# A change to a kernel

A Trainium2 kernel in Tile for eight cores. Each change is traced through the code before it is run; then its result is given, and at the end why.

## The inputs

From the reference program:

~~~python
D_MODEL = 1024
BATCH = 1
SEQ = 256
DEPTH = 2
HEAD_DIM = 64
N_BRANCH = 4
BRANCH_WIDTH = D_MODEL // N_BRANCH
N_META = 16
BLOCK = 128
N_FRONT_PAD = BLOCK - N_META
SB_HEADS = BRANCH_WIDTH // HEAD_DIM
GLA_HEADS = BRANCH_WIDTH // HEAD_DIM
GLA_DK = HEAD_DIM // 2
GLA_DV = HEAD_DIM
GLA_LOW_RANK = 16
GLA_GATE_NORMALIZER = 16.0
ML_HEADS = BRANCH_WIDTH // HEAD_DIM
ML_DH = HEAD_DIM
CONV_WIDTH = 4
RET_HEADS = BRANCH_WIDTH // HEAD_DIM
RET_DH = HEAD_DIM
D_FF = -(-8 * D_MODEL // (3 * 256)) * 256
ROPE_BASE = 10000.0
NORM_EPS = 1e-6
IN_SPLIT_SIZES = (
    BRANCH_WIDTH, BRANCH_WIDTH, BRANCH_WIDTH,
    GLA_HEADS * GLA_DK, GLA_HEADS * GLA_DK, GLA_HEADS * GLA_DV,
    GLA_HEADS * GLA_DV, GLA_LOW_RANK,
    2 * BRANCH_WIDTH, BRANCH_WIDTH, ML_HEADS, ML_HEADS, BRANCH_WIDTH,
    BRANCH_WIDTH, BRANCH_WIDTH, BRANCH_WIDTH, BRANCH_WIDTH,
    N_BRANCH * D_MODEL,
)
IN_WIDTH = sum(IN_SPLIT_SIZES)
kernel_name = "hybrid_sb_gla_mlstm_retnet_block"
def setup_float32(seed: int = 0) -> dict:
    key = jax.random.key(0)
    ks = jax.random.split(key, 24)
    def nrm(k, shape, scale):
        return jax.random.normal(k, shape, F32) * scale
    def gain(k, shape):
        return 1.0 + 0.02 * jax.random.normal(k, shape, F32)
    return {
        'x': nrm(ks[0], (BATCH, SEQ, D_MODEL), 1.0),
        'meta_tokens': nrm(ks[1], (N_META, D_MODEL), 1.0),
        'norm_mix_pre': gain(ks[2], (DEPTH, D_MODEL)),
        'norm_mix_post': gain(ks[3], (DEPTH, D_MODEL)),
        'norm_ffn_pre': gain(ks[4], (DEPTH, D_MODEL)),
        'norm_ffn_post': gain(ks[5], (DEPTH, D_MODEL)),
        'w_in': nrm(ks[6], (DEPTH, D_MODEL, IN_WIDTH), D_MODEL ** -0.5),
        'gla_w_gate_up': nrm(ks[7], (DEPTH, GLA_LOW_RANK, GLA_HEADS * GLA_DK), GLA_LOW_RANK ** -0.5),
        'gla_b_gate': nrm(ks[8], (DEPTH, GLA_HEADS * GLA_DK), 0.1),
        'gla_norm': gain(ks[9], (DEPTH, GLA_HEADS * GLA_DV)),
        'ml_conv': nrm(ks[10], (DEPTH, CONV_WIDTH, 2 * BRANCH_WIDTH), CONV_WIDTH ** -0.5),
        'ml_b_i': nrm(ks[11], (DEPTH, ML_HEADS), 0.1),
        'ml_b_f': jnp.linspace(3.0, 6.0, ML_HEADS, dtype=F32)[None, :] + nrm(ks[12], (DEPTH, ML_HEADS), 0.1),
        'ml_norm': gain(ks[13], (DEPTH, BRANCH_WIDTH)),
        'ret_norm': gain(ks[14], (DEPTH, BRANCH_WIDTH)),
        'w_branch': nrm(ks[15], (DEPTH, N_BRANCH, BRANCH_WIDTH, D_MODEL), BRANCH_WIDTH ** -0.5),
        'b_merge': nrm(ks[16], (DEPTH, N_BRANCH, D_MODEL), 0.1),
        'w_out': nrm(ks[17], (DEPTH, D_MODEL, D_MODEL), D_MODEL ** -0.5),
        'ffn_w_gate': nrm(ks[18], (DEPTH, D_MODEL, D_FF), D_MODEL ** -0.5),
        'ffn_w_up': nrm(ks[19], (DEPTH, D_MODEL, D_FF), D_MODEL ** -0.5),
        'ffn_w_down': nrm(ks[20], (DEPTH, D_FF, D_MODEL), D_FF ** -0.5),
    }
def setup_float32(seed=0):
    import zlib
    import numpy as np
    out = dict(_drawn_inputs(seed))
    spreads = {}
    factors = {'norm_ffn_post': 2.962,
     'gla_norm': 16.744,
     'ml_b_i': 64.0,
     'ml_norm': 18.404,
     'ret_norm': 18.164}
    for name, (base, spread) in spreads.items():
        noise = np.random.default_rng([zlib.crc32(name.encode()), seed]).standard_normal(out[name].shape)
        drawn = base * np.exp(spread * noise) if base else spread * noise
        out[name] = __import__('jax').numpy.asarray(drawn.astype(out[name].dtype))
    for name, factor in factors.items():
        out[name] = (out[name] * factor).astype(out[name].dtype)
    return out
def setup_inputs():
    return {k: jnp.asarray(v).astype(jnp.bfloat16) for k, v in setup_float32(0).items()}
~~~

## The kernel

This version passes the check below. Parts that the changes do not touch are left out, as marked.

~~~python
import contextlib
import numpy as np
import ml_dtypes
from concourse import mybir
import concourse.bass as bass
BF = mybir.dt.bfloat16
F32 = mybir.dt.float32
A = mybir.ActivationFunctionType
O = mybir.AluOpType
ALL = ("core_a", "core_b", "hbm")
L = 2
GR = [slice(0, 3), slice(3, 6), slice(6, 8)]
T = 272
Q = 136
KCOLS = [(0, 136), (60, 136), (120, 136)]
SOFF = [0, 136, 212]
KSZ = [128, 128, 16]
NS = 228
NEG = -30000.0
C_ID, C_SA, C_SB, C_NU, C_MS, C_MI, C_II, C_P01, C_BD = 0, 128, 162, 196, 324, 552, 780, 908, 1136
C_W = 1264
CB_N = 1329
F_D, F_R = 0, 228
CF_N = 636
def _consts():
    cb = np.zeros((8, 128, CB_N), np.float32)
    cf = np.zeros((8, 128, CF_N), np.float32)
    j = np.arange(Q)
    k = np.arange(128)
    for c in range(8):
        h, half = c // 2, c % 2
        pos = j + 68 if half else np.where(j < 68, j, j + 136)
        gam = np.log1p(-np.exp2(-5.0 - h))
        cb[c, :, C_ID:C_ID + 128] = np.eye(128)
        cb[c, :, C_NU:C_NU + 128] = -(k[:, None] >= k[None, :]).astype(np.float32)
        for b in range(3):
            lo, hi = KCOLS[b]
            kp = (128 * b + k)[:, None]
            qp = pos[None, lo:hi]
            real = kp < T
            s = slice(SOFF[b], SOFF[b] + hi - lo)
            strict = (kp < qp) & real
            incl = (kp <= qp) & real
            cb[c, :, C_MS:C_MS + NS][:, s] = np.where(strict, 0, NEG)
            cb[c, :, C_MI:C_MI + NS][:, s] = np.where(incl, 0, NEG)
            cb[c, :, C_P01:C_P01 + NS][:, s] = incl
            cf[c, :, F_D:F_D + NS][:, s] = np.where(incl, np.exp(gam * np.maximum(qp - kp, 0)), 0) * 0.125
        own0 = 1.0 if c == 0 else 0.0
        cb[c, :34, C_SA:C_SA + 34] = np.eye(34) * own0
        cb[c, :34, C_SB:C_SB + 34] = np.eye(34) * (1 - own0)
        cb[c, :, C_II:C_II + 128] = np.where(k[:, None] < 64, k[:, None] == k[None, :] % 64, (k[:, None] - 32) % 64 == k[None, :] % 64)
        cb[c, :, C_BD:C_BD + 128] = (k[:, None] // 64 == k[None, :] // 64) / 64.0
        inv = 10000.0 ** (-np.arange(32) / 32.0)
        p = np.concatenate([np.arange(T), pos])
        ang = inv[:, None] * p[None, :]
        cs, sn = np.cos(ang), np.sin(ang)
        cf[c, :, F_R:F_R + 272] = np.concatenate([cs, cs, sn, -sn], 0)[:, :272]
        cf[c, :, F_R + 272:F_R + 408] = np.concatenate([cs, cs, -sn, sn], 0)[:, 272:]
        cb[c, 52 + h, C_W + 32] = 1.0
        cb[c, 48 + h, C_W + 64] = 1.0
    return cb.astype(ml_dtypes.bfloat16), cf
def input_shard_spec():
    return {
        "w_branch": (None, None, None, ALL),
        "b_merge": (None, None, ALL),
        "ffn_w_gate": (None, None, ALL),
        "ffn_w_up": (None, None, ALL),
        "ffn_w_down": (None, ALL, None),
    }
def kernel(tc, ins, outs):
    nc = tc.nc
    v, s, g, pe, sy = nc.vector, nc.scalar, nc.gpsimd, nc.tensor, nc.sync
    act = s.activation
    cbh, cfh = _consts()
    cbd = nc.inline_tensor(cbh, name="cb_tab")
    cfd = nc.inline_tensor(cfh, name="cf_tab")
    pid = nc.partition_id()
    h = pid // 2
    half = pid % 2
    why = "follows from the core index, which is 0 to 7"
    xoff = nc.s_assert_within(pid * 34 - ((pid + 7) // 8) * 16, 0, 222, skip_runtime_bounds_check_because=why)
    q0 = nc.s_assert_within(half * 68, 0, 68, skip_runtime_bounds_check_because=why)
    q1 = nc.s_assert_within(204 - q0, 136, 204, skip_runtime_bounds_check_because=why)
    G = [list(range(8))]
    W = 1056
    with tc.sbuf_pool(name="cst", bufs=1) as cp, tc.sbuf_pool(name="wk", bufs=1) as wk, \
            tc.psum_pool(name="ps", bufs=1) as pp:
        def ps(tag, bufs, dt=F32, n=512):
            return pp.tile([128, n], dt, tag=tag, bufs=bufs, name=tag)
        CB = cp.tile([128, CB_N], BF, name="CB")
        CF = cp.tile([128, CF_N], F32, name="CF")
        xa = cp.tile([34, 1024], BF, name="xa")
        xb = cp.tile([34, 1024], BF, name="xb")
        PA = cp.tile([16, 128], BF, name="PA")
        PT = cp.tile([80, 128], BF, name="PT")
        PC = cp.tile([128, 96], F32, name="PC")
        x, meta = ins["x"], ins["meta_tokens"]
        cb0 = cbd[:][bass.ds(pid, 1)].rearrange("o p f -> (o p) f")
        s.dma_start(out=xa[0:16], in_=meta[:, :])
        s.dma_start(out=xb[:], in_=x[0, bass.ds(xoff, 34), :])
        sy.dma_start(out=CB[:, 0:C_NU], in_=cb0[:, 0:C_NU])
        s.preload_act_table_set("natural_log_exp_and_others")
        sy.dma_start(out=xa[16:34], in_=x[0, 0:18, :])
        sy.dma_start(out=PA[:], in_=ins["norm_mix_pre"][:, :].rearrange("l (k c) -> (l k) c", c=128))
        g.memset(PT[:], 0.0)
        def gate_load(l):
            sy.dma_start(out=Wxs[l][48:56, :], in_=cb0[48:56, C_W:C_W + 65])
            sy.dma_start(out=Wxs[l][32:48, 0:32], in_=ins["gla_w_gate_up"][l, :, bass.ds(h * 32, 32)])
        def load_params():
            for i, nm in enumerate(["norm_mix_post", "norm_ffn_pre", "norm_ffn_post"]):
                sy.dma_start(out=PT[16 * i:16 * i + 16], in_=ins[nm][:, :].rearrange("l (k c) -> (l k) c", c=128))
            sy.dma_start(out=PT[48:56], in_=ins["b_merge"][:, :, :].rearrange("l n c -> (l n) c"))
        def load_params2():
            mc = ins["ml_conv"][:, :, :].rearrange("l j c -> (l j) c")
            g.dma_start(out=PT[56:64, 0:64], in_=mc[:, bass.ds(h * 64, 64)])
            g.dma_start(out=PT[56:64, 64:128], in_=mc[:, bass.ds(h * 64 + 256, 64)])
            g.dma_start(out=PT[68:70, 0:32], in_=ins["gla_b_gate"][:, bass.ds(h * 32, 32)])
            g.dma_start(out=PT[68:70, 32:33], in_=ins["ml_b_f"][:, bass.ds(h, 1)])
            g.dma_start(out=PT[68:70, 64:65], in_=ins["ml_b_i"][:, bass.ds(h, 1)])
            g.dma_start(out=PT[64:66, 0:64], in_=ins["gla_norm"][:, bass.ds(h * 64, 64)])
            g.dma_start(out=PT[64:66, 64:128], in_=ins["ml_norm"][:, bass.ds(h * 64, 64)])
            g.dma_start(out=PT[66:68, 0:64], in_=ins["ret_norm"][:, bass.ds(h * 64, 64)])
        win = ins["w_in"]
        wA, wM, wB, wO, wG, wU, wD = ([] for _ in range(7))
        Wxs = [cp.tile([64, 65], BF, name=f"Wx{l}") for l in range(L)]
        for l in range(L):
            wA.append(cp.tile([128, 8, W], BF, name=f"wA{l}"))
            wM.append(cp.tile([128, 8, 4, 128], BF, name=f"wM{l}"))
            wB.append(cp.tile([128, 2, 4, 128], BF, name=f"wB{l}"))
            wO.append([cp.tile([128, 8, 512], BF, name=f"wO{i}", tag=f"wO{i}", bufs=1) for i in range(2)])
            wG.append(cp.tile([128, 8, 352], BF, name=f"wG{l}"))
            wU.append(cp.tile([128, 8, 352], BF, name=f"wU{l}"))
            wD.append(cp.tile([128, 3, 1024], BF, name=f"wD{l}"))
        def attn_loads(l):
            w = wA[l]
            def ld(dst, n, src):
                sy.dma_start(out=w[:, :, dst:dst + n], in_=win[l, :, src].rearrange("(k p) c -> p k c", p=128))
            def hd(base, n=64):
                return bass.ds(h * n + base, n)
            out = [lambda a=a: ld(*a) for a in [
                (64, 64, hd(256)), (0, 32, hd(896, 32)), (32, 16, slice(1536, 1552)), (48, 8, slice(2320, 2328)),
                (256, 64, hd(1552)), (320, 64, hd(1808)), (576, 64, hd(0)), (512, 64, hd(3352)),
                (128, 64, hd(2840)), (640, 64, hd(2584)), (192, 32, hd(768, 32)), (384, 64, hd(1280)), (448, 64, hd(2328)),
                (800, 64, hd(512)), (864, 64, hd(1024)), (928, 64, hd(2064)), (992, 64, hd(3096))]]
            return out
        def merge_load(l, n):
            sy.dma_start(out=wM[l][:, :, n, :], in_=win[l, :, bass.ds(pid * 128 + 3608 + n * 1024, 128)].rearrange("(k p) c -> p k c", p=128))
        def branch_load(l):
            wb = ins["w_branch"]
            for n, (base, blk) in enumerate([(64, 1), (0, 0), (64, 0), (0, 1)]):
                sy.dma_start(out=wB[l][base:base + 64, blk], in_=wb[l, n].rearrange("(h d) c -> d h c", d=64))
        def out_load(l, i, parts=(0, 4), n=4):
            for k0 in parts:
                sy.dma_start(out=wO[l][i][:, k0:k0 + n], in_=ins["w_out"][l, k0 * 128:(k0 + n) * 128, i * 512:(i + 1) * 512].rearrange("(k p) c -> p k c", p=128))
        def ffn_load(l):
            for wt, nm in ((wG, "ffn_w_gate"), (wU, "ffn_w_up")):
                for k0 in (0, 4):
                    sy.dma_start(out=wt[l][:, k0:k0 + 4], in_=ins[nm][l, k0 * 128:(k0 + 4) * 128].rearrange("(k p) c -> p k c", p=128))
        def down_load(l):
            sy.dma_start(out=wD[l][:, 0:2], in_=ins["ffn_w_down"][l, 0:256].rearrange("(k p) c -> p k c", p=128))
            sy.dma_start(out=wD[l][0:96, 2], in_=ins["ffn_w_down"][l, 256:352])
        ones = cp.tile([128, 128], BF, name="ones")
        v.memset(ones[:], 1.0)
        onew = cp.tile([128, 256], BF, name="onew")
        v.memset(onew[:], 1.0)
        for l in range(L):
            v.memset(Wxs[l][32:64, :], 0.0)
            v.memset(wA[l][:, :, 56:64], 0.0)
        load_params2()
        la = attn_loads(0)
        cfc = cfd[:][bass.ds(pid, 1)].rearrange("o p f -> (o p) f")
        for i in range(8):
            la[i]()
            if i == 5:
                gate_load(0)
                load_params()
        sy.dma_start(out=CB[:, C_NU:C_P01], in_=cb0[:, C_NU:C_P01])
        for i in (8, 9, 10):
            la[i]()
        sy.dma_start(out=CF[:, F_R:CF_N], in_=cfc[:, F_R:CF_N])
        for i in (13, 14, 15, 16, 11, 12):
            la[i]()
        sy.dma_start(out=CB[:, C_P01:C_W], in_=cb0[:, C_P01:C_W])
        sy.dma_start(out=CF[:, 0:F_R], in_=cfc[:, 0:F_R])
        for n in (3, 2, 1, 0):
            merge_load(0, n)
        branch_load(0)
        out_load(0, 0, (0, 2, 4), 2)
        ident = CB[:, C_ID:C_ID + 128]
        negU = CB[:, C_NU:C_NU + 128]
        ms = CB[:, C_MS:C_MS + NS]
        mi = CB[:, C_MI:C_MI + NS]
        p01 = CB[:, C_P01:C_P01 + NS].bitcast(mybir.dt.int16)
        II = CB[:, C_II:C_II + 128]
        BD = CB[:, C_BD:C_BD + 128]
        Dret = CF[:, F_D:F_D + NS]
        RT = CF[:, F_R:F_R + 408]
        negones = cp.tile([128, 128], BF, name="negones")
        v.memset(negones[:], -1.0)
        onesm = cp.tile([128, 128], BF, name="onesm")
        v.memset(onesm[:], 1.0 / 1024)
        eps = cp.tile([128, 1], F32, name="eps")
        v.memset(eps[:], 1e-6)
        sbk = cp.tile([128, 384], BF, name="sbk")
        glk = cp.tile([32, 384], BF, name="glk")
        mlk = cp.tile([64, 384 + Q], BF, name="mlk")
        rtk = cp.tile([128, 384], BF, name="rtk")
        DK = cp.tile([65, 384], F32, name="DK")
        DQ = cp.tile([65, Q], F32, name="DQ")
        xr = cp.tile([128, 275], BF, name="xr")
        for t in (sbk, glk, rtk):
            v.memset(t[:, 272:384], 0.0)
        v.memset(mlk[:, 272:384], 0.0)
        v.memset(xr[:, 0:3], 0.0)
        v.memset(DK[:], 0.0)
        v.memset(DQ[:], 0.0)
        v.memset(DK[32:33, :], 1.0)
        v.memset(DQ[64:65, :], 1.0)
        Wcs = [cp.tile([128, 4, 128], BF, name=f"Wc{l}") for l in range(L)]
        identf = cp.tile([128, 128], F32, name="identf")
        g.tensor_copy(identf[:], ident)
        pgl = cp.tile([128, NS], BF, name="pgl")
        v.memset(pgl[:], 0.0)
        D2 = cp.tile([128, Q], F32, name="D2")
        v.memset(D2[:], 1.0)
        hn = [[cp.tile([128, 4, 272], BF, name=f"hn{l}{i}") for i in range(2)] for l in range(L)]
        fT = [[cp.tile([128, 4, 272], BF, name=f"fT{l}{i}") for i in range(2)] for l in range(L)]
        ya = [[cp.tile([128, 8, Q], BF, name=f"ya{l}{i}") for i in range(2)] for l in range(L)]
        ma = [cp.tile([128, 8, 34], BF, name=f"ma{l}") for l in range(L)]
        pa = [[cp.tile([128, 8, (c.stop - c.start) * 34], BF, name=f"pa{l}{i}") for i, c in enumerate(GR)] for l in range(L)]
        shared = [t[:] for t in hn[0] + hn[1] + fT[0] + fT[1] + ya[0] + ya[1] + ma + pa[0]]
        def warm(n, tag=("gt", 1)):
            t = ps(*tag)
            for _ in range(n):
                pe.matmul(t[:, 0:256], lhsT=ones[:], rhs=onew[:], start=True, stop=True)
        def col(i):
            return PC[:, i:i + 1]
        def gain(i, l):
            return PC[:, i * 16 + 8 * l:i * 16 + 8 * l + 8].unsqueeze(2).to_broadcast([128, 8, 34])
        with contextlib.ExitStack() as stk:
            stk.enter_context(tc.manual_schedule(engines={mybir.EngineType.PE, mybir.EngineType.SP}))
            cc = stk.enter_context(tc.collective(replica_groups=G, shared_outs=shared, sems=17))
            sems = list(cc.sems)
            def xchg(dst, src, **kw):
                sem = sems.pop(0)
                inc = cc.remote_dma_broadcast_einops(dst, src, remote_sem=sem, **kw)
                return sem, inc, dst
            def arrive(x3):
                cc.wait_inc(x3[0], x3[1], acquire=[x3[2]])
            hT = cp.tile([128, 8, 34], F32, name="hT")
# ... lines 251 to 254 left out
            for k in range(8):
                pe.matmul(hv[:, k, :], lhsT=xa[:, k * 128:(k + 1) * 128], rhs=CB[0:34, C_SA:C_SA + 34], start=True, stop=False)
                pe.matmul(hv[:, k, :], lhsT=xb[:, k * 128:(k + 1) * 128], rhs=CB[0:34, C_SB:C_SB + 34], start=False, stop=True)
            v.tensor_copy(hT[:], hv)
            pe.transpose(pt_ps[:, 0:16], PA[:, :], ident[0:16, 0:16])
            v.tensor_copy(PC[:, 0:16], pt_ps[:, 0:16])
            mhe = wk.tile([128, 34], F32, name="mhe")
            hg = wk.tile([128, 8, 34], F32, name="hg")
            def over_k(ap):
                return ap.unsqueeze(1).to_broadcast([128, 8, 34])
            def mean_mm(out, src):
                for k in range(8):
                    pe.matmul(out, lhsT=onesm[:], rhs=src[:, k], start=(k == 0), stop=(k == 7))
            def send(src, r, dst):
                x3s = []
                for i in range(2):
                    hb = wk.tile([128, 4, 34], BF, name=f"hb{i}")
                    v.tensor_tensor(hb[:], src[:, 4 * i:4 * i + 4], over_k(r)[:, 4 * i:4 * i + 4], O.mult)
                    x3 = xchg(dst[i][:].rearrange("p k (r f) -> p k r f", r=8), hb[:], repeat="R p k f -> S p k R f")
                    x3s.append((x3[0], x3[1], dst[i][:]))
                return x3s
            def mark(dst, src):
                g.tensor_copy(dst, src)
            def two_norms(parts, gi, l, gj, lj, dst):
                AE = mybir.EngineType
                two = tc.manual_schedule(engines={AE.PE, AE.DVE, AE.Activation, AE.Pool, AE.SP})
                two.__enter__()
                sq = wk.tile([128, 8, 34], BF, name="sq")
                pg = wk.tile([128, 8, 34], F32, name="pg")
                pgg = wk.tile([128, 8, 34], F32, name="pgg")
                cd = wk.tile([128, 8, 2, 34], BF, name="cd")
                hs2 = wk.tile([128, 8, 34], F32, name="hs2")
                se, u, xx, lt, r1 = (wk.tile([128, 34], F32, name=nm) for nm in ("se", "u", "xx", "lt", "r1"))
# ... lines 288 to 305 left out
                for k in range(8):
                    pe.matmul(m2v, lhsT=onesm[:], rhs=cd[:, k], start=(k == 0), stop=(k == 7))
                act(lt[:], mp[:, 0:34], A.Ln, bias=eps[:])
                act(se[:], lt[:], A.Exp, scale=0.5)
                v.scalar_tensor_tensor(u[:], mp[:, 0:34], 1e-6, mhe[:], O.add, O.mult)
                v.tensor_tensor(hs2[:], hg[:], over_k(se[:]), O.mult)
# ... lines 312 to 314 left out
                v.tensor_scalar(xx[:], xx[:], 1e-30, None, O.max)
                act(u[:], xx[:], A.Ln)
                act(u[:], u[:], A.Exp, scale=-0.5)
                for i in (0, 4):
                    v.tensor_tensor(hs2[:, i:i + 4], hs2[:, i:i + 4], pgg[:, i:i + 4], O.add)
                x3s = send(hs2, u[:], dst)
                act(r1[:], lt[:], A.Exp, scale=-0.5)
                act(lt[:], lt[:], A.Exp, scale=-1.0)
                v.tensor_tensor(pg[:], pg[:], over_k(r1[:]), O.mult)
                v.tensor_tensor(hT[:], hT[:], pg[:], O.add)
# ... lines 325 to 331 left out
            sq = wk.tile([128, 8, 34], BF, name="sq")
# ... lines 333 to 335 left out
            r0_ = wk.tile([128, 34], F32, name="r1")
            act(r0_[:], mp[:, 0:34], A.Ln, bias=eps[:])
            act(r0_[:], r0_[:], A.Exp, scale=-0.5)
            v.tensor_scalar(mhe[:], mp[:, 0:34], 1e-6, None, O.add)
            warm(13)
            for x3 in send(hg, r0_[:], hn[0]):
                arrive(x3)
            for l in range(L):
                w = wA[l]
                H = hn[l]
                Wx, Wc = Wxs[l], Wcs[l]
                bias = PC[:, 84 + l:85 + l]
                hq = wk.tile([128, 8, Q], BF, name="hq")
                for i in range(2):
                    v.tensor_copy(hq[:, 4 * i:4 * i + 4, 0:68], H[i][:, :, bass.ds(q0, 68)])
                    v.tensor_copy(hq[:, 4 * i:4 * i + 4, 68:136], H[i][:, :, bass.ds(q1, 68)])
                def projA(c0, n=128, t=None, ks=range(8)):
                    if t is None:
                        t = ps("pj", 3)
                    for k in ks:
                        pe.matmul(t[0:n, 0:272], lhsT=w[:, k, c0:c0 + n], rhs=H[k // 4][:, k % 4, :], start=(k == 0), stop=(k == 7))
                    return t
                def projB(t, o0, c0, n=128):
                    for k in range(8):
                        pe.matmul(t[0:n, o0:o0 + Q], lhsT=w[:, k, c0:c0 + n], rhs=hq[:, k, :], start=(k == 0), stop=(k == 7))
                def scores(t, kt, qt, base, n, first=True, last=True):
                    for b in range(3):
                        lo, hi = KCOLS[b]
                        pe.matmul(t[:, SOFF[b]:SOFF[b] + hi - lo], lhsT=kt[base:base + n, b * 128:(b + 1) * 128],
                                  rhs=qt[:, lo:hi], start=first, stop=(b == 2) if last is None else last)
                def pv(out, vt, c0, p):
                    for b in range(3):
                        lo, hi = KCOLS[b]
                        pe.matmul(out[:, lo:hi], lhsT=vt[0:KSZ[b], b, c0:c0 + 64],
                                  rhs=p[0:KSZ[b], SOFF[b]:SOFF[b] + hi - lo], start=(b == 0), stop=(b == 2))
                V = wk.tile([128, 3, 256], BF, name="V")
                def projV(b):
                    vp = ps("pj", 3)
                    n = KSZ[b]
                    for k in range(8):
                        pe.matmul(vp[0:n, 0:256], lhsT=H[k // 4][:, k % 4, 128 * b:128 * b + n], rhs=w[:, k, 800:1056], start=(k == 0), stop=(k == 7))
                    if b != 1:
                        act(V[0:n, b, :], vp[0:n, 0:256], A.Copy)
                    else:
                        v.tensor_copy(V[0:n, b, :], vp[0:n, 0:256])
                mg = wk.tile([128, 4, 272], F32, name="mg", bufs=1)
                def merge_mm(n, t=None, ks=range(8)):
                    if t is None:
                        t = ps("pj", 3)
                    for k in ks:
                        pe.matmul(t[:, 0:272], lhsT=wM[l][:, k, n, :], rhs=H[k // 4][:, k % 4, :], start=(k == 0), stop=(k == 7))
                    return t
                def merge_gate(n, t):
                    act(mg[:, n, :], t[:, 0:272], A.Sigmoid, bias=col(64 + 4 * l + n))
                g.tensor_copy(w[:, :, 704:736], w[:, :, 672:704])
                g.tensor_copy(w[:, :, 736:768], w[:, :, 640:672])
                AE = mybir.EngineType
                att = tc.manual_schedule(engines={AE.PE, AE.DVE, AE.Activation, AE.SP})
                att.__enter__()
                a1 = projA(0, ks=range(4))
                a3 = projA(256, ks=range(4))
                projA(0, t=a1, ks=range(4, 8))
                projA(256, t=a3, ks=range(4, 8))
                ch = wk.tile([64, 272], BF, name="ch")
                cl = wk.tile([64, 272], BF, name="cl")
                gk = wk.tile([32, 272], F32, name="gk")
                sbq = wk.tile([128, Q], BF, name="sbq")
                act(ch[32:56, :], a1[32:56, 0:272], A.Copy)
                act(xr[:, 3:275], a3[:, 0:272], A.Copy)
                if l:
                    gp = ps("gt", 1)
                    projB(gp, Q, 512)
                    act(sbq[64:128, :], gp[64:128, Q:2 * Q], A.Copy, scale=0.125)
                v.tensor_tensor(cl[32:56, :], a1[32:56, 0:272], ch[32:56, :], O.subtract)
                if l == 0:
                    pt2 = ps("po", 2, BF, 1024)
                    pe.transpose(pt2[:, 0:80], PT[:, :], ident[0:80, 0:80])
                    v.tensor_copy(PC[:, 16:96], pt2[:, 0:80])
                    g.tensor_tensor(hg[:], hT[:], gain(2, 0), O.mult)
                    for ll in range(L):
                        for j in range(4):
                            (v if ll == 0 else g).tensor_scalar(Wcs[ll][:, j, :], ident, col(72 + 4 * ll + j), None, O.mult)
                if l:
                    v.tensor_copy(sbk[64:128, 0:272], a1[64:128, 0:272])
                    v.tensor_copy(gk[:], a1[0:32, 0:272])
                else:
                    warm(2)
                gg = ps("po", 2)
                pe.matmul(gg[0:65, 0:272], lhsT=Wx[32:56, 0:65], rhs=ch[32:56, :], start=True, stop=False)
                pe.matmul(gg[0:65, 0:272], lhsT=Wx[32:56, 0:65], rhs=cl[32:56, :], start=False, stop=True)
                if l == 0:
                    warm(1)
                    gp = ps("gt", 1)
                    projB(gp, Q, 512)
                    act(sbq[64:128, :], gp[64:128, Q:2 * Q], A.Copy, scale=0.125)
                    v.tensor_copy(sbk[64:128, 0:272], a1[64:128, 0:272])
                    v.tensor_copy(gk[:], a1[0:32, 0:272])
                cv = ps("po", 2)
                for j in range(4):
                    pe.matmul(cv[:, 0:272], lhsT=Wc[:, j, :], rhs=xr[:, j:j + 272], start=(j == 0), stop=(j == 3))
                ssb = ps("sc", 2)
                pe.matmul(ssb[:, 0:NS], lhsT=ident, rhs=ms, start=True, stop=False)
                scores(ssb, sbk, sbq[64:128, :], 64, 64, False, None)
                ga = wk.tile([33, 272], F32, name="ga")
                act(ga[:], gg[0:33, 0:272], A.Abs, bias=bias[0:33])
                act(ga[:], ga[:], A.Exp, scale=-1.0)
                act(ga[:], ga[:], A.Ln, bias=1.0)
                gm = wk.tile([33, 272], F32, name="gm")
                v.tensor_scalar(gm[:], gg[0:33, 0:272], bias[0:33], 0.0, O.add, O.min)
                ct = wk.tile([128, 272], F32, name="ct")
                v.tensor_scalar(ct[:], cv[:, 0:272], -40.0, None, O.max)
                na = wk.tile([128, NS], F32, name="na")
                act(na[:], ssb[:, 0:NS], A.Abs)
                act(na[:], na[:], A.Exp, scale=-1.0)
                act(na[:], na[:], A.Ln, bias=1.0)
                act(ct[:], ct[:], A.Exp, scale=-1.0)
                act(ct[:], ct[:], A.Ln, bias=1.0)
                act(ct[:], ct[:], A.Exp, scale=-1.0)
                cum = wk.tile([33, 272], F32, name="cum")
                mr = wk.tile([64, 2, 272], F32, name="mr")
                mq = wk.tile([64, Q], F32, name="mq")
                cb2 = wk.tile([32, 2], F32, name="cb2")
                cq = wk.tile([32, Q], F32, name="cq")
                sp = wk.tile([128, NS], BF, name="sp")
                v.tensor_tensor_scan(cum[:], gm[:], ga[:], 0.0, O.add, O.subtract)
                v.scalar_tensor_tensor(DK[64:65, 0:272], gg[64:65, 0:272], bias[64:65], cum[32:33, :], O.add, O.subtract)
                v.scalar_tensor_tensor(sp[:], ssb[:, 0:NS], 0.0, na[:], O.max, O.add)
                v.tensor_tensor_scan(mr[32:33, 0, :], DK[64:65, 0:272], DK[64:65, 0:272], -1e30, O.max, O.max)
                g.tensor_scalar(cb2[:, 0:1], cum[0:32, 135:136], 1.0 / 16, None, O.mult)
                g.tensor_scalar(cb2[:, 1:2], cum[0:32, 135:136], -1.0 / 16, None, O.mult)
                for o, qq in ((0, q0), (68, q1)):
                    g.tensor_copy(cq[:, o:o + 68], cum[0:32, bass.ds(qq, 68)])
                for o, qq in ((0, q0), (68, q1)):
                    v.tensor_scalar(DQ[32:33, o:o + 68], mr[32:33, 0, bass.ds(qq, 68)], -1.0, None, O.mult)
                g.tensor_tensor(mr[32:33, 1, :], mr[32:33, 0, :], cum[32:33, :], O.add)
                for o, qq in ((0, q0), (68, q1)):
                    g.tensor_scalar(mq[32:33, o:o + 68], mr[32:33, 1, bass.ds(qq, 68)], -1.0, 40.0, O.mult, O.min)
                a2 = projA(128, 96)
                rq = ps("pj", 3)
                projB(rq, 0, 640)
                v.tensor_tensor(mlk[:, 0:272], cv[64:128, 0:272], ct[64:128, :], O.mult)
                for o, qq in ((0, q0), (68, q1)):
                    v.tensor_tensor(mlk[:, 384 + o:452 + o], cv[0:64, bass.ds(qq, 68)], ct[0:64, bass.ds(qq, 68)], O.mult)
                zk = wk.tile([128, 272], BF, name="zk")
                v.tensor_tensor(zk[0:64, :], a2[0:64, 0:272], RT[0:64, 0:272], O.mult)
                v.tensor_tensor(zk[64:128, :], a2[0:64, 0:272], RT[64:128, 0:272], O.mult)
                zq = wk.tile([128, Q], BF, name="zq")
                v.tensor_tensor(zq[:], rq[:, 0:Q], RT[:, 272:408], O.mult)
                gc = wk.tile([128, 2, Q], F32, name="gc")
                gc2 = gc[:].rearrange("p a b -> p (a b)")
                def branch_gates():
                    v.tensor_scalar(gc2, gp[:, 0:2 * Q], -40.0, None, O.max)
                    act(gc2, gc2, A.Exp, scale=-1.0)
                    act(gc2, gc2, A.Ln, bias=1.0)
                    act(gc2, gc2, A.Exp, scale=-1.0)
                if l:
                    projB(gp, 0, 384)
                for b in range(3):
                    lo, hi = KCOLS[b]
                    pe.matmul(ssb[:, SOFF[b]:SOFF[b] + hi - lo], lhsT=negU[0:KSZ[b], :],
                              rhs=sp[0:KSZ[b], SOFF[b]:SOFF[b] + hi - lo], start=False, stop=False, skip_group_check=True)
                    for b2 in range(b + 1, 3):
                        l2, h2 = KCOLS[b2]
                        pe.matmul(ssb[:, SOFF[b] + l2 - lo:SOFF[b] + h2 - lo], lhsT=negones[0:KSZ[b2], :],
                                  rhs=sp[0:KSZ[b2], SOFF[b2]:SOFF[b2] + h2 - l2], start=False, stop=False, skip_group_check=True)
                asb = wk.tile([128, NS], BF, name="asb")
                act(asb[:], ssb[:, 0:NS], A.Exp)
                kf = wk.tile([32, 272], F32, name="kf")
                act(kf[:], cum[0:32, :], A.Exp, scale=-1.0 / 16, bias=cb2[:, 0:1])
                act(cq[:], cq[:], A.Exp, scale=1.0 / 16, bias=cb2[:, 1:2])
                if l:
                    projV(0)
                else:
                    warm(3, ("pj", 3))
                dml = ps("sc", 2)
                pe.matmul(dml[:, 0:NS], lhsT=ident, rhs=mi, start=True, stop=False)
                for b in range(3):
                    lo, hi = KCOLS[b]
                    pe.matmul(dml[:, SOFF[b]:SOFF[b] + hi - lo], lhsT=DK[:, b * 128:(b + 1) * 128], rhs=DQ[:, lo:hi], start=False, stop=(b == 2))
                sml = ps("sc", 2)
                scores(sml, mlk, mlk[:, 384:384 + Q], 0, 64)
                kr = ps("po", 2)
                pe.matmul(kr[:, 0:272], lhsT=II, rhs=zk[:], start=True, stop=True)
                wml = wk.tile([128, NS], F32, name="wml")
                act(wml[:], dml[:, 0:NS], A.Exp)
                act(rtk[:, 0:272], kr[:, 0:272], A.Copy)
                glq = wk.tile([32, Q], BF, name="glq")
                v.tensor_tensor(glk[:, 0:272], gk[:], kf[:], O.mult)
                for o, qq in ((0, q0), (68, q1)):
                    v.scalar_tensor_tensor(glq[:, o:o + 68], a2[64:96, bass.ds(qq, 68)], 32.0 ** -0.5, cq[:, o:o + 68], O.mult, O.mult)
                pml = wk.tile([128, NS], BF, name="pml")
                v.scalar_tensor_tensor(pml[:], sml[:, 0:NS], 0.125, wml[:], O.mult, O.mult)
                if l:
                    branch_gates()
# ... lines 530 to 533 left out
                scores(sgl, glk, glq[:], 0, 32)
                v.copy_predicated(pgl[:], p01, sgl[:, 0:NS])
                srt = ps("sc", 2)
                scores(srt, rtk, zq[:], 0, 128)
                prt = wk.tile([128, NS], BF, name="prt")
                if l == 0:
                    projB(gp, 0, 384)
                v.tensor_tensor(prt[:], srt[:, 0:NS], Dret, O.mult)
                if l == 0:
                    branch_gates()
# ... lines 544 to 547 left out
                fl = wk.tile([128, Q], F32, name="fl")
                act(fl[64:128, :], pf[64:128, 0:Q], A.Exp, scale=2.0)
                gn0, gn1 = col(80 + l), col(82 + l)
                v.scalar_tensor_tensor(gc[0:64, 0, :], gp[0:64, 0:Q], gn0[0:64], gc[0:64, 0, :], O.mult, O.mult)
                v.tensor_scalar(gc[64:128, 0, :], gc[64:128, 0, :], gn0[64:128], None, O.mult)
                v.scalar_tensor_tensor(gc[0:64, 1, :], gp[0:64, Q:2 * Q], gn1[0:64], gc[0:64, 1, :], O.mult, O.mult)
                projV(2)
                t3 = merge_mm(3, None, range(3))
                ys = wk.tile([128, 2, Q], BF, name="ys")
                hs = wk.tile([128, 2, Q], BF, name="hs")
                hr = wk.tile([128, 2, Q], F32, name="hr")
                ad = wk.tile([128, Q], F32, name="ad")
# ... lines 560 to 577 left out
                v.scalar_tensor_tensor(hr[:, 0, :], D2[:], 1e-6, hp[:, 0:Q], O.mult, O.add)
                act(hr[:, 0, :], hr[:, 0, :], A.Ln)
                hp1 = ps("pj", 3)
                pe.matmul(hp1[0:64, 0:Q], lhsT=BD[0:64, 0:64], rhs=hs[0:64, 1, :], start=True, stop=True)
                v.tensor_tensor(gc[:, 0, :], gc[:, 0, :], pm[:, 0:Q], O.mult)
                act(hr[:, 0, :], hr[:, 0, :], A.Exp, scale=-0.5)
                act(hr[0:64, 1, :], hp1[0:64, 0:Q], A.Ln, bias=eps[0:64])
                act(hr[0:64, 1, :], hr[0:64, 1, :], A.Exp, scale=-0.5)
                v.tensor_tensor(gc[0:64, 1, :], gc[0:64, 1, :], pr[0:64, 0:Q], O.mult)
                x3s = [None, None]
# ... lines 588 to 605 left out
                prods = wk.tile([128, 4, 272], BF, name="prods", bufs=1)
# ... lines 607 to 625 left out
                mb = wk.tile([128, 8, 34], BF, name="mb")
                mbf = mb[:].rearrange("p a b -> p (a b)")
                for c in (slice(0, 136), slice(136, 272)):
                    v.tensor_tensor(prods[:, 3, c], ts[1][:, c], mg[:, 0, c], O.mult)
                    pe.matmul(msum[c.start // 136][:, 0:136], lhsT=ident, rhs=prods[:, 3, c], start=False, stop=True, skip_group_check=True)
                act(mbf[:, 0:136], msum[0][:, 0:136], A.Copy)
                v.tensor_copy(mbf[:, 136:272], msum[1][:, 0:136])
                arrive(xchg(ma[l][:], mb[:], rearrange="R p S f -> S p R f"))
# ... lines 634 to 636 left out
                def in_groups(ts):
                    return [t[:, 0:(c.stop - c.start) * 34].rearrange("p (k f) -> p k f", f=34) for t, c in zip(ts, GR)]
# ... lines 639 to 651 left out
                if l == L - 1:
                    stk.close()
                    stk.enter_context(tc.manual_schedule(engines={mybir.EngineType.PE, mybir.EngineType.SP}))
                    fin = [cp.tile([128, 8, 512], BF, name=f"fin{i}", tag=f"wO{i}", bufs=1)[0:34, :, 0:384] for i in range(2)]
                    fin.append(wA[0][0:34, :, 0:256])
                    cc = stk.enter_context(tc.collective(replica_groups=G, shared_outs=[t[:] for t in pa[l]] + fin, sems=6))
                    sems.extend(cc.sems)
                hid = wk.tile([128, 3, 272], BF, name="hid")
                r0 = 16 if l == L - 1 else 0
                rs = slice(r0, 272)
                ft = wk.tile([128, 3, 272], F32, name="ft", bufs=1)
                tgs = [ps("pj", 3) for _ in range(3)]
                def gate_mm(m, ks):
                    n = 128 if m < 2 else 96
                    for k in ks:
                        pe.matmul(tgs[m][0:n, rs], lhsT=wG[l][:, k, m * 128:m * 128 + n], rhs=fT[l][k // 4][:, k % 4, rs], start=(k == 0), stop=(k == 7))
                for m, ks in ((0, range(4)), (1, range(4)), (0, range(4, 8)), (1, range(4, 8)), (2, range(8))):
                    gate_mm(m, ks)
                for m in range(3):
# ... lines 671 to 673 left out
                    v.tensor_scalar(f, tg[0:n, rs], -40.0, None, O.max)
                    act(f, f, A.Exp, scale=-1.0)
                    act(f, f, A.Ln, bias=1.0)
                    act(f, f, A.Exp, scale=-1.0)
                    v.tensor_tensor(f, tg[0:n, rs], f, O.mult)
                for m in range(3):
# ... lines 680 to 684 left out
                pb = [wk.tile([128, 8, c.stop - c.start, 34], BF, name=f"pb{i}", bufs=1) for i, c in enumerate(GR)]
# ... lines 686 to 690 left out
                def down(t, c, m):
                    n = 128 if m < 2 else 96
                    pe.matmul(t[:, rs], lhsT=wD[l][0:n, m, c * 128:(c + 1) * 128], rhs=hid[0:n, m, rs], start=(m == 0), stop=(m == 2))
# ... lines 694 to 699 left out
                for c in range(8):
# ... lines 701 to 712 left out
                    for dst, sr in cps:
                        if c % 2:
                            act(dst, sr, A.Copy)
                        else:
                            v.tensor_copy(dst, sr)
                    if c in (2, 5, 7):
                        px.append(xchg(pa[l][i][:], pb[i][:].rearrange("p s k f -> p s (k f)"), rearrange="R p S f -> S p R f"))
                if l == L - 1:
                    hrow = wk.tile([128, 4, 272], F32, name="mg", bufs=1)[0:34].rearrange("p a b -> p (a b)")
# ... lines 722 to 750 left out
            sq = wk.tile([128, 8, 34], BF, name="sq")
            og = wk.tile([128, 8, 34], BF, name="og")
# ... lines 753 to 761 left out
            rr = wk.tile([34, 1], F32, name="rr")
            act(rr[:], mp[0:34, 0:1], A.Ln, bias=eps[0:34])
            act(rr[:], rr[:], A.Exp, scale=-0.5)
            orow = wk.tile([128, 4, 272], BF, name="prods", bufs=1)[0:34].rearrange("p a b -> p (a b)")
            fx = []
# ... lines 767 to 776 left out
        for i, (a, b) in enumerate(cuts):
            e = (sy, s, sy)[i]
            e.dma_start(out=o[0, 18:256, a:b].rearrange("(r i) c -> i r c", r=7), in_=fin[i][:, 1:8, :])
            e.dma_start(out=o[0, 0:18, a:b], in_=fin[i][16:34, 0, :])
~~~

## The check

Each version is built for the chip and then run in the instruction-level simulator with its race detector on. The run must end, and the outputs must be finite and agree with the reference within bounds. A version can fail by a data race, a semaphore race, a deadlock, NaN or inf, wrong values, a read of memory that it has not written, or a refusal by the build. The simulator fills memory that was never written with NaN and refuses most reads of bytes that still belong to an earlier tile. Tile gives a tile its slot at its first write; tiles of one tag take their slots in the order in which the code first writes them, while other ready work may be reordered; a deadlock over slots is found when the kernel is built.

## Change 1, to the kernel above

~~~diff
--- before.py
+++ after.py
@@ -17,16 +17,17 @@
 KSZ = [128, 128, 16]
 NS = 228
 NEG = -30000.0
-C_ID, C_SA, C_SB, C_NU, C_MS, C_MI, C_II, C_P01, C_BD = 0, 128, 162, 196, 324, 552, 780, 908, 1136
-C_W = 1264
-CB_N = 1329
+C_ID, C_SA, C_SB, C_NU, C_MS, C_MI, C_II, C_BD = 0, 128, 162, 196, 324, 552, 780, 908
+C_W = 1036
+CB_N = 1101
 F_D, F_R = 0, 228
-CF_N = 636
+CF_N = 500
 def _consts():
     cb = np.zeros((8, 128, CB_N), np.float32)
     cf = np.zeros((8, 128, CF_N), np.float32)
     j = np.arange(Q)
     k = np.arange(128)
+    mj = np.where(k < 64, k, (k - 32) % 64)
     for c in range(8):
         h, half = c // 2, c % 2
         pos = j + 68 if half else np.where(j < 68, j, j + 136)
@@ -43,19 +44,16 @@
             incl = (kp <= qp) & real
             cb[c, :, C_MS:C_MS + NS][:, s] = np.where(strict, 0, NEG)
             cb[c, :, C_MI:C_MI + NS][:, s] = np.where(incl, 0, NEG)
-            cb[c, :, C_P01:C_P01 + NS][:, s] = incl
             cf[c, :, F_D:F_D + NS][:, s] = np.where(incl, np.exp(gam * np.maximum(qp - kp, 0)), 0) * 0.125
         own0 = 1.0 if c == 0 else 0.0
         cb[c, :34, C_SA:C_SA + 34] = np.eye(34) * own0
         cb[c, :34, C_SB:C_SB + 34] = np.eye(34) * (1 - own0)
-        cb[c, :, C_II:C_II + 128] = np.where(k[:, None] < 64, k[:, None] == k[None, :] % 64, (k[:, None] - 32) % 64 == k[None, :] % 64)
+        cb[c, :, C_II:C_II + 128] = np.where(k[:, None] < 64, k[:, None] == mj[None, :], (k[:, None] - 32) % 64 == mj[None, :])
         cb[c, :, C_BD:C_BD + 128] = (k[:, None] // 64 == k[None, :] // 64) / 64.0
         inv = 10000.0 ** (-np.arange(32) / 32.0)
-        p = np.concatenate([np.arange(T), pos])
-        ang = inv[:, None] * p[None, :]
+        ang = inv[:, None] * np.arange(T)[None, :]
         cs, sn = np.cos(ang), np.sin(ang)
-        cf[c, :, F_R:F_R + 272] = np.concatenate([cs, cs, sn, -sn], 0)[:, :272]
-        cf[c, :, F_R + 272:F_R + 408] = np.concatenate([cs, cs, -sn, sn], 0)[:, 272:]
+        cf[c, :, F_R:F_R + 272] = np.concatenate([cs, cs, sn, -sn], 0)
         cb[c, 52 + h, C_W + 32] = 1.0
         cb[c, 48 + h, C_W + 64] = 1.0
     return cb.astype(ml_dtypes.bfloat16), cf
@@ -101,7 +99,7 @@
         sy.dma_start(out=CB[:, 0:C_NU], in_=cb0[:, 0:C_NU])
         s.preload_act_table_set("natural_log_exp_and_others")
         sy.dma_start(out=xa[16:34], in_=x[0, 0:18, :])
-        sy.dma_start(out=PA[:], in_=ins["norm_mix_pre"][:, :].rearrange("l (k c) -> (l k) c", c=128))
+        s.dma_start(out=PA[:], in_=ins["norm_mix_pre"][:, :].rearrange("l (k c) -> (l k) c", c=128))
         g.memset(PT[:], 0.0)
         def gate_load(l):
             sy.dma_start(out=Wxs[l][48:56, :], in_=cb0[48:56, C_W:C_W + 65])
@@ -174,13 +172,12 @@
             if i == 5:
                 gate_load(0)
                 load_params()
-        sy.dma_start(out=CB[:, C_NU:C_P01], in_=cb0[:, C_NU:C_P01])
+        sy.dma_start(out=CB[:, C_NU:C_W], in_=cb0[:, C_NU:C_W])
         for i in (8, 9, 10):
             la[i]()
         sy.dma_start(out=CF[:, F_R:CF_N], in_=cfc[:, F_R:CF_N])
         for i in (13, 14, 15, 16, 11, 12):
             la[i]()
-        sy.dma_start(out=CB[:, C_P01:C_W], in_=cb0[:, C_P01:C_W])
         sy.dma_start(out=CF[:, 0:F_R], in_=cfc[:, 0:F_R])
         for n in (3, 2, 1, 0):
             merge_load(0, n)
@@ -190,11 +187,12 @@
         negU = CB[:, C_NU:C_NU + 128]
         ms = CB[:, C_MS:C_MS + NS]
         mi = CB[:, C_MI:C_MI + NS]
-        p01 = CB[:, C_P01:C_P01 + NS].bitcast(mybir.dt.int16)
+        p01t = cp.tile([128, NS], BF, name="p01t")
+        p01 = p01t[:].bitcast(mybir.dt.int16)
         II = CB[:, C_II:C_II + 128]
         BD = CB[:, C_BD:C_BD + 128]
         Dret = CF[:, F_D:F_D + NS]
-        RT = CF[:, F_R:F_R + 408]
+        RT = CF[:, F_R:F_R + 272]
         negones = cp.tile([128, 128], BF, name="negones")
         v.memset(negones[:], -1.0)
         onesm = cp.tile([128, 128], BF, name="onesm")
@@ -387,8 +385,7 @@
                     return t
                 def merge_gate(n, t):
                     act(mg[:, n, :], t[:, 0:272], A.Sigmoid, bias=col(64 + 4 * l + n))
-                g.tensor_copy(w[:, :, 704:736], w[:, :, 672:704])
-                g.tensor_copy(w[:, :, 736:768], w[:, :, 640:672])
+                g.tensor_copy(w[:, :, 704:768], w[:, :, 640:704])
                 AE = mybir.EngineType
                 att = tc.manual_schedule(engines={AE.PE, AE.DVE, AE.Activation, AE.SP})
                 att.__enter__()
@@ -412,6 +409,7 @@
                     pe.transpose(pt2[:, 0:80], PT[:, :], ident[0:80, 0:80])
                     v.tensor_copy(PC[:, 16:96], pt2[:, 0:80])
                     g.tensor_tensor(hg[:], hT[:], gain(2, 0), O.mult)
+                    g.tensor_scalar(p01t[:], mi, -1.0, None, O.is_ge)
                     for ll in range(L):
                         for j in range(4):
                             (v if ll == 0 else g).tensor_scalar(Wcs[ll][:, j, :], ident, col(72 + 4 * ll + j), None, O.mult)
@@ -427,7 +425,6 @@
                     warm(1)
                     gp = ps("gt", 1)
                     projB(gp, Q, 512)
-                    act(sbq[64:128, :], gp[64:128, Q:2 * Q], A.Copy, scale=0.125)
                     v.tensor_copy(sbk[64:128, 0:272], a1[64:128, 0:272])
                     v.tensor_copy(gk[:], a1[0:32, 0:272])
                 cv = ps("po", 2)
@@ -440,6 +437,8 @@
                 act(ga[:], gg[0:33, 0:272], A.Abs, bias=bias[0:33])
                 act(ga[:], ga[:], A.Exp, scale=-1.0)
                 act(ga[:], ga[:], A.Ln, bias=1.0)
+                if l == 0:
+                    act(sbq[64:128, :], gp[64:128, Q:2 * Q], A.Copy, scale=0.125)
                 gm = wk.tile([33, 272], F32, name="gm")
                 v.tensor_scalar(gm[:], gg[0:33, 0:272], bias[0:33], 0.0, O.add, O.min)
                 ct = wk.tile([128, 272], F32, name="ct")
@@ -480,7 +479,8 @@
                 v.tensor_tensor(zk[0:64, :], a2[0:64, 0:272], RT[0:64, 0:272], O.mult)
                 v.tensor_tensor(zk[64:128, :], a2[0:64, 0:272], RT[64:128, 0:272], O.mult)
                 zq = wk.tile([128, Q], BF, name="zq")
-                v.tensor_tensor(zq[:], rq[:, 0:Q], RT[:, 272:408], O.mult)
+                for o, qq in ((0, q0), (68, q1)):
+                    v.tensor_tensor(zq[:, o:o + 68], rq[:, o:o + 68], RT[:, bass.ds(qq, 68)], O.mult)
                 gc = wk.tile([128, 2, Q], F32, name="gc")
                 gc2 = gc[:].rearrange("p a b -> p (a b)")
                 def branch_gates():
~~~

### Trace

1. The diff, hunk by hunk.
 - Constants: `C_P01` goes, `C_BD` becomes 908, `C_W` 1036, `CB_N` 1101, `CF_N` 500. This alters the shapes of CB and CF.
 - `_consts`: the 0/1 mask is dropped, `C_II` is built with `mj`, and the rope table keeps only 272 columns.
 - PA load: moved from the `sy` queue to the `s` queue.
 - Loads: one DMA now covers `CB[:, C_NU:C_W]`, and the load of `C_P01:C_W` goes.
 - Views: a new tile `p01t` (128 x 228 bf16) with an int16 view, and `RT` narrowed to 272 columns.
 - `w[:, :, 704:768]` becomes a straight copy of `640:704` on GpSimd.
 - `p01t` is written by a GpSimd `tensor_scalar` in layer 0.
 - The layer 0 ScalarE copy into `sbq[64:128, :]` moves from just after `projB(gp, Q, 512)` to after the `ga` Ln.
 - `zq` is formed by two 68-column multiplies through `bass.ds(qq, 68)`.

2. Constant offsets. ID 0..128, SA 128..162, SB 162..196, NU 196..324, MS 324..552, MI 552..780, II 780..908, BD 908..1036, W 1036..1101. The widths 128, 34, 34, 128, 228, 228, 128, 128, 65 follow one another without overlap. The DMA over 196..1036 fills NU through BD in CB. The last 65 columns are read only from DRAM, by `cb0[48:56, C_W:C_W + 65]`, which ends at 1101 = `CB_N`. `CF[:, F_R:CF_N]` is 228..500, 272 columns, matching `RT`. No name `C_P01` is left in the printed code.

3. Is the new rotary form the same product? Keys: `zk` rows 0..63 hold k1·c, k2·c; rows 64..95 hold k1·s and rows 96..127 hold -k2·s. For an output column m below 32, `mj` = m; the matching rows are m and 96+m (since (96+m-32) % 64 = m), giving k1c - k2s. For m = 40, the rows are 40 and 72, giving k2c + k1s. So rows 0..31 are kr1 and 32..63 are kr2. For m = 64, `mj` = 32, which is kr2; for m = 96, `mj` = 0, which is kr1.
 Queries: weight columns 704..767 now repeat 640..703, so `rq` rows 64..95 are q1 and 96..127 are q2. With the table rows s and -s, `zq` is q1c, q2c, q1s, -q2s. The contraction gives q1c·kr1 + q2c·kr2 + q1s·kr2 - q2s·kr1 = (q1c - q2s)kr1 + (q2c + q1s)kr2. That is the rotated dot product, so the sign change and the dropped swap cancel.

4. Query columns of `zq`. With half 0, q0 = 0 and q1 = 204; the table columns are 0..67 and 204..271, which equal `pos` for j below 68 and j + 136 above. With half 1, q0 = 68 and q1 = 136, which is j + 68 throughout. The last column read is 271, inside 272. The two writes cover 0..67 and 68..135 of `zq`. One operand is PSUM and the other SBUF, so VectorE's limit of one PSUM tensor input holds.

5. The mask. `g.tensor_scalar(p01t[:], mi, -1.0, None, O.is_ge)` gives 1 where mi is 0 and 0 where it is -30000 (rounded to bf16, still far below -1). The three spans 0..136, 136..212, 212..228 fill all 228 columns of mi, with padding keys set to NEG by `& real`. Bf16 1.0 is nonzero as int16, as the old table's entries were. All operands are SBUF, as GpSimd requires. The write is traced in layer 0 ahead of `v.copy_predicated(pgl[:], p01, sgl[:, 0:NS])`, and Tile's tracking orders that read after it. Layer 1 reads the same persistent tile.

6. PA on the ACT queue. The load and its reader `pe.transpose(pt_ps[:, 0:16], PA[:, :], ...)` have a tracked dependency; the issuing engine changes nothing in the bytes. Space: CB shrinks by 456 bytes per partition, `p01t` adds 456, and CF shrinks by 544.

7. The moved copy into `sbq`. Who writes `sbq` before its first read in layer 0? The tile is made by `sbq = wk.tile([128, Q], BF, name="sbq")`. The first writer in code is guarded by `if l:`, so it is skipped at l = 0. The old layer 0 writer stood between `projB(gp, Q, 512)` and `v.tensor_copy(sbk[64:128, 0:272], ...)`; that line is removed. After it the code goes on in this order:
 - `cv = ps("po", 2)` and its four matmuls.
 - `ssb = ps("sc", 2)`, then `pe.matmul(ssb[:, 0:NS], lhsT=ident, rhs=ms, ...)`.
 - `scores(ssb, sbk, sbq[64:128, :], 64, 64, False, None)`, three matmuls that read `sbq[64:128]` at columns 0..136, 60..136, 120..136.
 - `ga` with Abs, Exp, Ln.
 - Only now, `if l == 0: act(sbq[64:128, :], gp[64:128, Q:2 * Q], A.Copy, scale=0.125)`.

8. Could scheduling put the write first? Tile derives its dependencies from the order in which accesses are traced. The matmuls are traced first, so the copy becomes a write after a read and has to wait for them. `att` moreover keeps PE and Activation in manual order. No edge makes the matmuls wait for the copy; they wait for `sbk` and `ssb` alone.

9. Could `sbq` hold bytes from something earlier? It is the first tile of that name, and Tile gives it a slot only at its first write. At the matmul the tile therefore has had no write at all, with no layer 0 predecessor to supply stale content. The bytes are either never written or another tile's. The ranges left out lie elsewhere: none stands between the tile's creation and the scores, so no unseen line can supply the write.

10. Layer 1 for comparison. There the copy stands under `if l:`, right after `projB(gp, Q, 512)`, ahead of the scores. That layer is sound; the fault is in layer 0 alone. The remaining user of `gp`, `projB(gp, 0, 384)`, writes columns 0..135 later and is tracked against the copy's read.

11. Weighing. The rotary rewrite, the offsets, the mask and the loads close. One fault is certain on every schedule and every core: the stick-breaking score matmuls of layer 0 read `sbq` before anything writes it. NaN would follow only if the read itself were let through. The forecast is a failure as a read of never-written memory.

Verdict before the run: it reads memory that it has not written, or goes out of bounds (chance of passing: 3 in 100).

### Result

The version read memory that it had not written, or went out of bounds.

~~~text
concourse.bass_interp.WorkerFailure: Worker process crashed during simulation: 1 (exit code 1), 2 (exit code 1), 3 (exit code 1), 4 (exit code 1), 5 (exit code 1), 6 (exit code 1), 7 (exit code 1), 8 (exit code 1)
Worker 1 raised RuntimeError: Attempt to read data for sbuf tensor sbq_359 (id: 82) accessed memory that's uninitialized
(The other workers' errors are in this exception's `raised`, and on stderr.)
~~~

## Trying a fix

Step 7 found this fault. The message names `sbq_359`, the tile made by `sbq = wk.tile([128, Q], BF, name="sbq")`, and all eight workers, 1 to 8, crashed. A repair has to put the layer 0 write of `sbq[64:128, :]` in the code ahead of `scores(ssb, sbk, ...)`; directly after `projB(gp, Q, 512)` both its input and its place in ScalarE's manual order are ready.

~~~diff
--- before.py
+++ after.py
@@ -426,4 +426,5 @@
                     gp = ps("gt", 1)
                     projB(gp, Q, 512)
+                    act(sbq[64:128, :], gp[64:128, Q:2 * Q], A.Copy, scale=0.125)
                     v.tensor_copy(sbk[64:128, 0:272], a1[64:128, 0:272])
                     v.tensor_copy(gk[:], a1[0:32, 0:272])
@@ -438,6 +439,4 @@
                 act(ga[:], ga[:], A.Exp, scale=-1.0)
                 act(ga[:], ga[:], A.Ln, bias=1.0)
-                if l == 0:
-                    act(sbq[64:128, :], gp[64:128, Q:2 * Q], A.Copy, scale=0.125)
                 gm = wk.tile([33, 272], F32, name="gm")
                 v.tensor_scalar(gm[:], gg[0:33, 0:272], bias[0:33], 0.0, O.add, O.min)
~~~

The copy is again traced before the three score matmuls, so they wait for it and read written bytes, in the order that the passing kernel had. The first fault may have hidden a second one: the rotary rewrite, the mask from `mi` with `is_ge` on GpSimd, or the packed table offsets. The sums for these close in the trace: 1101 and 500 columns, and 456 bytes for `p01t` within what CB gave up. What is left is mainly the untested `is_ge` write into bf16. Chance of passing: 91 in 100.

The patched version passed the check.

The run confirms that with the copy back after `projB(gp, Q, 512)` the check finds nothing more, so no second fault that the check can see stood behind the first; the patched version was not run on a chip. The patch cures the fault. It gives up one part of the change, the layer 0 copy behind the `ga` Ln. Since the `ga` lines need `gg` and `bias` but not `sbq`, moving them ahead of the copy, with the copy still ahead of `scores(ssb, sbk, ...)`, would keep that part.

## Why change 1 failed

In a kernel unrolled like this one, the bytes that a matmul takes must have been written earlier in code order. The rule comes from how Tile tracks accesses: a reader waits only for writes traced before it. Before the change the layer 0 copy stood directly after `projB(gp, Q, 512)`, ahead of the scores; the change put it behind them, so they had no write of `sbq` to wait for.

A chip would be harmed as well: the matmuls would take whatever lay in SBUF as layer 0's scaled query, by the code's own order.

The trace in hindsight. Step 7 decided it, by listing the code order from the removed line to the moved copy; step 9 closed off stale content from an earlier `sbq`. Recounted, the offsets (908 + 128 = 1036, 1036 + 65 = 1101), the 272 rope columns and the space balance (456 bytes off CB, 456 for `p01t`, 544 off CF) hold. One phrase is wrong: step 10 calls `projB(gp, 0, 384)` the remaining user of `gp`, though `branch_gates()` and two of the `gc` multiplies read `gp` later; the verdict does not rest on it. The patched version keeps the rotary rewrite, the `p01t` mask and the merged table load, and its pass settles in the simulator that together they give acceptable values, as steps 2 to 6 found. The deciding lines were all printed.

To carry over. When a write is moved later in the code, check in every branch and loop trip, the first layer above all, that it still precedes every read, on any engine, that needs its value.
